# A change to a kernel

A Trainium2 kernel in Tile. Each change is traced through the code before it is run; then its result is given, and at the end why.

## The inputs

From the reference program:

~~~python
D_MODEL = 1024
BATCH = 1
SEQ = 1024
DEPTH = 2
GRID_W = 64
CTX_LEN = 256
N_GROUPS = 4
GROUP_W = D_MODEL // N_GROUPS
HEAD_DIM = 64
N_HEADS = GROUP_W // HEAD_DIM
NA_WIN_ROWS = 8
NA_WIN_COLS = 16
SGU_CHUNK = 128
DIFF_QK_DIM = HEAD_DIM // 2
ROPE_BASE = 10000.0
D_FF = 4 * D_MODEL
Q_BLOCK = 128
EPS = 1e-6
COL_FOURIER = 0
COL_NA = GROUP_W
COL_SGU = 4 * GROUP_W
COL_DIFF = 6 * GROUP_W
D_IN = 9 * GROUP_W
kernel_name = "hymba_style_fourier_na_sgu_diffattn_dit"
_drawn_inputs = setup_inputs
def setup_inputs(seed: int = 0) -> dict:
    key = jax.random.key(seed)
    ks = jax.random.split(key, 24)
    f32 = jnp.float32
    def nrm(k, shape, s):
        return jax.random.normal(k, shape, f32) * s
    return {
        "x": nrm(ks[0], (BATCH, SEQ, D_MODEL), 1.0),
        "c": nrm(ks[1], (BATCH, D_MODEL), 1.0),
        "ctx": nrm(ks[2], (BATCH, CTX_LEN, D_MODEL), 1.0),
        "c_ctx": nrm(ks[3], (D_MODEL,), 1.0),
        "ada_w": nrm(ks[4], (DEPTH, D_MODEL, 6 * D_MODEL), 0.5 * D_MODEL ** -0.5),
        "ada_b": nrm(ks[5], (DEPTH, 6 * D_MODEL), 0.01),
        "norm1_g": 1.0 + nrm(ks[6], (DEPTH, D_MODEL), 0.02),
        "norm2_g": 1.0 + nrm(ks[7], (DEPTH, D_MODEL), 0.02),
        "w_in": nrm(ks[8], (DEPTH, D_MODEL, D_IN), D_MODEL ** -0.5),
        "w_out": nrm(ks[9], (DEPTH, D_MODEL, D_MODEL), D_MODEL ** -0.5),
        "na_rpb": nrm(ks[10], (DEPTH, N_HEADS, 2 * NA_WIN_ROWS - 1, 2 * NA_WIN_COLS - 1), 0.1),
        "sgu_ln_g": 1.0 + nrm(ks[11], (DEPTH, GROUP_W), 0.02),
        "sgu_ln_b": nrm(ks[12], (DEPTH, GROUP_W), 0.02),
        "sgu_w": nrm(ks[13], (DEPTH, N_HEADS, SGU_CHUNK, SGU_CHUNK), SGU_CHUNK ** -0.5),
        "sgu_b": 1.0 + nrm(ks[14], (DEPTH, N_HEADS, SGU_CHUNK), 0.02),
        "diff_lq1": nrm(ks[15], (DEPTH, DIFF_QK_DIM), 0.1),
        "diff_lk1": nrm(ks[16], (DEPTH, DIFF_QK_DIM), 0.1),
        "diff_lq2": nrm(ks[17], (DEPTH, DIFF_QK_DIM), 0.1),
        "diff_lk2": nrm(ks[18], (DEPTH, DIFF_QK_DIM), 0.1),
        "diff_subln_g": 1.0 + nrm(ks[19], (DEPTH, HEAD_DIM), 0.02),
        "w_ff1": nrm(ks[20], (DEPTH, D_MODEL, D_FF), D_MODEL ** -0.5),
        "w_ff2": nrm(ks[21], (DEPTH, D_FF, D_MODEL), D_FF ** -0.5),
        "final_g": 1.0 + nrm(ks[22], (D_MODEL,), 0.02),
    }
def setup_inputs(seed=0):
    import zlib
    import numpy as np
    out = dict(_drawn_inputs(seed))
    spreads = {}
    factors = {'norm1_g': 8.0,
     'norm2_g': 4.533,
     'na_rpb': 41.314,
     'sgu_ln_g': 8.0,
     'sgu_ln_b': 8.0,
     'sgu_b': 8.0,
     'diff_lq1': 8.0,
     'diff_lk1': 8.0,
     'diff_lq2': 8.0,
     'diff_lk2': 8.0,
     'diff_subln_g': 64.0,
     'final_g': 8.069}
    for name, (base, spread) in spreads.items():
        noise = np.random.default_rng([zlib.crc32(name.encode()), seed]).standard_normal(out[name].shape)
        drawn = base * np.exp(spread * noise) if base else spread * noise
        out[name] = __import__('jax').numpy.asarray(drawn.astype(out[name].dtype))
    for name, factor in factors.items():
        out[name] = (out[name] * factor).astype(out[name].dtype)
    return out
~~~

## The kernel

This version passes the check below. Parts that the changes do not touch are left out, as marked.

~~~python
# ... lines 1 to 4 stand in the diff
import concourse.tile as tile
from concourse import mybir
from concourse._compat import with_exitstack
F32 = mybir.dt.float32
F32R = mybir.dt.float32r
I32 = mybir.dt.int32
ACTF = mybir.ActivationFunctionType
ALU = mybir.AluOpType
AX = mybir.AxisListType.X
PSUM = bass.MemoryType.PSUM
DRAM = bass.MemoryType.DRAM
P = 128
D = 1024
KT = 8
NX = 1024
NC = 256
NT = NX + NC
DEPTH = 2
EPS = 1e-6
GELU_A = 0.044715
# ... lines 25 to 46 stand in the diff
        return tp.tile(list(shape), dt, tag="t2k", name=name)
    def f2k(name, dt=F32, shape=(P, 512)):
        return tp.tile(list(shape), dt, tag="f2k", bufs=4, name=name)
    def acc(name="acc"):
        return pp.tile([P, 512], F32, tag="acc", bufs=2, name=name)
    def pvp(name="pv"):
        return pp.tile([P, 512], F32, tag="pv", bufs=1, name=name)
    def trp(name="tr"):
        return pp.tile([P, 512], F32, tag="tr", bufs=2, name=name)
    def sps(name="s"):
        return pp.tile([P, 512], F32, tag="s", bufs=3, name=name)
    ident = perm.tile([P, P], F32, name="ident")
    dma(out=ident, in_=T["ident"])
    swap = perm.tile([P, P], F32, name="swap")
    dma(out=swap, in_=T["swap"])
    ones = perm.tile([P, 2], F32, name="ones")
    V.memset(ones, 1.0)
    bones = perm.tile([P, 2], F32, name="bones")
    dma(out=bones, in_=T["bones"])
    def rsqrt(src, n, scale, name, eps=EPS):
        a = sp.tile([P, n], F32, tag=f"rs_a{n}", name="rs_a")
        y = sp.tile([P, n], F32, tag=f"rs_y{n}", name=name)
        u = sp.tile([P, n], F32, tag=f"rs_u{n}", name="rs_u")
        if eps == 0.0 and scale == 1.0:
            a = src
        else:
            V.tensor_scalar(out=a, in0=src, scalar1=scale, scalar2=eps, op0=ALU.mult, op1=ALU.add)
        V.tensor_scalar(out=y.bitcast(I32), in0=a.bitcast(I32), scalar1=-0.5,
                        scalar2=1597463007.0, op0=ALU.mult, op1=ALU.add)
        for _ in range(3):
            V.scalar_tensor_tensor(out=u, in0=y, scalar=-0.5, in1=y, op0=ALU.mult, op1=ALU.mult)
            V.tensor_tensor(out=u, in0=u, in1=a, op=ALU.mult)
            V.scalar_tensor_tensor(out=y, in0=u, scalar=1.5, in1=y, op0=ALU.add, op1=ALU.mult)
        return y
    def split(raw, hi, lo, eng=None):
        act(out=hi, in_=raw, func=ACTF.Copy)
        (eng or G).tensor_tensor(out=lo, in0=raw, in1=f(hi), op=ALU.subtract)
    def load_w(src, shape):
        raw = wp.tile(shape, F32, tag="wr", bufs=2, name="wr")
        hi = wp.tile(shape, F32R, tag="wh", bufs=2, name="wh")
        lo = wp.tile(shape, F32R, tag="wl", bufs=2, name="wl")
        dma(out=raw, in_=src)
        split(raw, hi, lo)
        return hi, lo
    def mm3(ps, wh, wl, rh, rl, ks, first=True, last=True):
        n = len(ks)
        for i, k in enumerate(ks):
            mm(ps, wh(k), rh(k), start=first and i == 0, stop=False)
            mm(ps, wh(k), rl(k), start=False, stop=False)
            mm(ps, wl(k), rh(k), start=False, stop=last and i == n - 1)
    def new_h(i, name):
        n = BLK[i][1]
        return (hp.tile([P, KT, n], F32R, tag=f"hh{i}", name=f"{name}h{i}"),
                hp.tile([P, KT, n], F32R, tag=f"hl{i}", name=f"{name}l{i}"))
    def inv_rms(x, n):
        ac = t2k("nacc")
        for k in range(KT):
            if k == 0:
                act(out=ac[:, :n], in_=x[:, 0, :], func=ACTF.Square)
            else:
                sq = t2k("nsq")
                act(out=sq[:, :n], in_=x[:, k, :], func=ACTF.Square)
                V.tensor_tensor(out=ac[:, :n], in0=ac[:, :n], in1=sq[:, :n], op=ALU.add)
# ... lines 110 to 115 left out
        for j in range(nt):
            mm(rb[:, j * P:(j + 1) * P], r[:, j:j + 1].to_broadcast([P, P]), ident, start=True, stop=True)
# ... lines 118 to 131 left out
    sc = perm.tile([P, KT, 2], F32, name="sc")
    dma(out=cT, in_=T["cT"])
    act(out=sc, in_=cT, func=ACTF.Tanh, scale=0.5)
    V.scalar_tensor_tensor(out=sc, in0=sc, scalar=1.0, in1=cT, op0=ALU.add, op1=ALU.mult)
    V.tensor_scalar(out=sc, in0=sc, scalar1=0.5, scalar2=None, op0=ALU.mult)
    scs = perm.tile([P, KT, 4], F32R, name="scs")
    act(out=scs[:, :, 0:2], in_=sc, func=ACTF.Copy)
    V.tensor_tensor(out=scs[:, :, 2:4], in0=sc, in1=f(scs[:, :, 0:2]), op=ALU.subtract)
    hot = perm.tile([P, 2, 2], F32, name="hot")
# ... lines 141 to 143 left out
    fold = perm.tile([4, 2], F32, name="fold")
    dma(out=fold, in_=T["fold"])
    adas = []
    for l in range(DEPTH):
        m = perm.tile([P, 48, 2], F32, name=f"ada{l}")
        b = perm.tile([P, 48], F32, name=f"adab{l}")
        g1 = perm.tile([P, KT], F32, name=f"n1g{l}")
        g2 = perm.tile([P, KT], F32, name=f"n2g{l}")
        dma(out=b, in_=T["ada_b"][l])
        dma(out=g1, in_=T["norm1_g"][l])
        dma(out=g2, in_=T["norm2_g"][l])
        adas.append((m, b, g1, g2))
    def ada_done(l, n, ps, rows, comb):
        m, b, _, _ = adas[l]
        row = f2k("adar")
        act(out=row[0:rows, :], in_=ps[0:rows, :], func=ACTF.Copy)
        tr = acc("adat")
        for j in range(4):
            mm(tr[:, 2 * j:2 * j + 2], row[0:rows, j * P:(j + 1) * P], comb, start=True, stop=True)
        V.tensor_tensor(out=m[:, 4 * n:4 * n + 4, :], in0=tr[:, 0:8].rearrange("p (j s) -> p j s", s=2),
                        in1=b[:, 4 * n:4 * n + 4].unsqueeze(2).to_broadcast([P, 4, 2]), op=ALU.add)
    def ada_first(n, tag):
        ps = acc("ada")
        wt = hp.tile([P, KT, 512], F32, tag=tag, name="adaw")
# ... lines 168 to 171 left out
        ada_done(0, n, ps, 2, ident[0:2, 0:2])
    def ada_slow(l, n):
        a = [f2k("aa") for _ in range(2)]
        for k in range(KT):
            raw = f2k("ar")
            dma(out=raw, in_=T["ada_w"][l, n, :, k, :])
            for z in range(2):
                if k == 0:
                    V.tensor_scalar(out=a[z], in0=raw, scalar1=sc[:, k, z:z + 1], scalar2=None, op0=ALU.mult)
                else:
                    V.scalar_tensor_tensor(out=a[z], in0=raw, scalar=sc[:, k, z:z + 1], in1=a[z],
                                           op0=ALU.mult, op1=ALU.add)
        return a
    def ada_sum(l, n, a):
# ... lines 186 to 188 left out
        ada_done(l, n, ps, 2, ident[0:2, 0:2])
    def ada_chunk(l, n):
        ps = acc("ada")
        for q in range(4):
            wh, wl = load_w(T["ada_w"][l, n, :, 2 * q:2 * q + 2, :], [P, 2, 512])
            for k in range(2):
                kk = 2 * q + k
                mm(ps[0:4, :], scs[:, kk, :], wh[:, k, :], start=kk == 0, stop=False)
                mm(ps[0:4, :], scs[:, kk, :], wl[:, k, :], start=False, stop=kk == KT - 1)
        ada_done(l, n, ps, 4, fold)
        yield 3.5
    def ada_scale(l, which):
        m, _, g1, g2 = adas[l]
        g = (g1, g2)[which]
        A = perm.tile([P, KT, 2], F32, name=f"A{l}{which}")
        o = 8 if which == 0 else 32
        V.scalar_tensor_tensor(out=A, in0=m[:, o:o + 8, :], scalar=1.0,
                               in1=g.unsqueeze(2).to_broadcast([P, KT, 2]), op0=ALU.add, op1=ALU.mult)
        return A
# ... lines 208 to 226 stand in the diff
        blocks_k = [0, 1, 2]
        def proj(mt, blocks, evac):
            wh, wl = load_w(T["w_inm"][l, mt], [P, KT, P])
            for i in blocks:
                n = BLK[i][1]
                ps = acc("pj")
                mm3(ps[:, :n], lambda k: wh[:, k, :], lambda k: wl[:, k, :],
                    lambda k: h[i][0][:, k, :], lambda k: h[i][1][:, k, :], range(KT))
                evac(i, ps[:, :n], n)
                yield 0.0102 * n
        def proj_v(g, ntt, evac):
            w = [load_w(T["w_inv"][l, g, q], [P, 4, 256]) for q in range(2)]
            for t0 in range(0, ntt, 2):
                ps = acc("pv")
                for t in (t0, t0 + 1):
                    i = min(t // 4, 2)
                    o = t * P - BLK[i][0]
                    pt = ps[:, (t - t0) * 256:(t - t0 + 1) * 256]
                    for k in range(KT):
                        wh, wl = w[k // 4]
                        a, b = h[i][0][:, k, o:o + P], h[i][1][:, k, o:o + P]
                        mm(pt, a, wh[:, k % 4, :], start=k == 0, stop=False)
                        mm(pt, a, wl[:, k % 4, :], start=False, stop=False)
                        mm(pt, b, wh[:, k % 4, :], start=False, stop=k == KT - 1)
                evac(t0, ps.rearrange("p (t c) -> p t c", t=2))
                yield 5.2
        return proj, proj_v
    def put_y(l, yd, ch0, nch, c0, n, hi, lo):
        dma(out=yd[0, ch0:ch0 + nch, c0:c0 + n], in_=f(hi))
        dma(out=yd[1, ch0:ch0 + nch, c0:c0 + n], in_=f(lo))
    def fourier(l, proj, bpool, yd):
        last = l == DEPTH - 1
        for mt in range(2):
            a = bpool.tile([P, NT], F32, tag="fs", bufs=3, name="aT")
# ... lines 261 to 263 left out
            yield from proj(mt, [0, 1] if last else [0, 1, 2], evac)
            bd = f2k("bd")
            dma(out=bd[:, 0:256], in_=T["bdcs"])
            bcos, bsin = bd[:, 0:P], bd[:, P:256]
            if not last:
                fourier_ctx(mt, a[:, NX:NT], bcos, bsin, yd, l)
                yield 2.0
            e = f2k("fe")
            o = f2k("fo")
            rev = a[:, 513:1024][:, ::-1]
            V.tensor_tensor(out=e[:, 1:512], in0=a[:, 1:512], in1=rev, op=ALU.add)
# ... lines 275 to 277 left out
            m2 = sp.tile([P, 2], F32, tag="m2", name="m2")
            V.tensor_reduce(out=m2, in_=e.rearrange("p (n t) -> p t n", t=2), axis=AX, op=ALU.add)
            m3 = sp.tile([P, 2], F32, tag="m3", name="m3")
            V.tensor_tensor(out=m3[:, 0:1], in0=m2[:, 0:1], in1=m2[:, 1:2], op=ALU.subtract)
            V.tensor_tensor(out=m3[:, 0:1], in0=m3[:, 0:1], in1=a[:, 512:513], op=ALU.add)
# ... lines 283 to 286 left out
            mid = sp.tile([P, 1], F32, tag="mid", name="mid")
            V.tensor_scalar(out=mid, in0=pm[:, 0:1], scalar1=1.0 / 256, scalar2=None, op0=ALU.mult)
            rr = f2k("rr", F32R)
# ... lines 290 to 292 left out
            alt = f2k("alt")
            dma(out=alt[0:1, :], in_=T["alt"])
            ah, al = f2k("alth", F32R), f2k("altl", F32R)
            split(alt[0:1, :], ah[0:1, :], al[0:1, :], V)
            t1 = None
            for which, (src, m) in enumerate(((e, bcos), (o, bsin))):
# ... lines 299 to 301 left out
                fc = bpool.tile([P, 2, 512], F32R, tag="fs", bufs=3, name="fc")
# ... lines 303 to 340 left out
        V.tensor_tensor(out=e[:, 1:128], in0=a[:, 1:128], in1=rev, op=ALU.add)
        V.tensor_copy(out=e[:, 0:1], in_=a[:, 0:1])
        V.tensor_tensor(out=o[:, 1:128], in0=a[:, 1:128], in1=rev, op=ALU.subtract)
# ... lines 344 to 351 left out
        V.tensor_tensor(out=lo[:, 0:256], in0=pc[:, 0:256], in1=f(hi)[:, 0:256], op=ALU.subtract)
        act(out=hi[0:1, 256:384], in_=pc[0:1, 256:384], func=ACTF.Copy)
        V.tensor_tensor(out=lo[0:1, 256:384], in0=pc[0:1, 256:384], in1=f(hi)[0:1, 256:384], op=ALU.subtract)
# ... lines 355 to 366 left out
        V.tensor_tensor(out=yl[:, 0:256], in0=ps[:, 0:256], in1=f(yh)[:, 0:256], op=ALU.subtract)
# ... lines 368 to 371 left out
        V.scalar_tensor_tensor(out=q[:, :n], in0=q[:, :n], scalar=1.0 / GELU_A, in1=ps, op0=ALU.add, op1=ALU.mult)
        act(out=q[:, :n], in_=q[:, :n], func=ACTF.Tanh, scale=GELU_A * GELU_B)
        u = f2k(name)
        V.scalar_tensor_tensor(out=u[:, :n], in0=q[:, :n], scalar=1.0, in1=ps, op0=ALU.add, op1=ALU.mult)
        return u
    def sgu(l, proj, proj_v, bpool, yd):
        last = l == DEPTH - 1
# ... lines 379 to 384 left out
        dma(out=sw, in_=T["sgu_w"][l])
# ... lines 386 to 388 left out
        dma(out=lg, in_=T["sgu_ln_g"][l:l + 1, :].to_broadcast([P, 256]))
        dma(out=lb, in_=T["sgu_ln_b"][l:l + 1, :].to_broadcast([P, 256]))
        vn = [bpool.tile([P, 5, 256], F32, tag="fs", bufs=3, name="vn") for _ in range(2)]
        def evac_v(t0, ps):
            u = gelu2(ps.rearrange("p t c -> p (t c)"), 512, "gv").rearrange("p (t c) -> p t c", t=2)
            st = sp.tile([P, 2, 6], F32, tag="bst", name="bst")
# ... lines 395 to 412 left out
        def evac_u(mt):
            def ev(i, ps, n):
# ... lines 415 to 431 left out
                put_y(l, yd, 512 + mt * P, P, BLK[i][0], n, hi[:, :n], lo[:, :n])
            return ev
        for mt in range(2):
            yield from proj(6 + mt, [0, 1] if last else [0, 1, 2], evac_u(mt))
    SC = 32.0 ** -0.5
    BP = [None]
    def evac_vtok(dst, t2k):
        def ev(t0, ps):
            for j in range(2):
                v = t2k("vt", F32R)
                vv = v.rearrange("p (h z d) -> p h z d", h=4, z=2)
                s = ps[:, j, :].rearrange("p (h d) -> p h d", h=4)
                act(out=vv[:, :, 0, :], in_=s, func=ACTF.Copy)
                V.tensor_tensor(out=vv[:, :, 1, :], in0=s, in1=f(vv[:, :, 0, :]), op=ALU.subtract)
                t = t0 + j
                dma(out=dst[t * P:(t + 1) * P].rearrange("t h c -> t (h c)"), in_=f(v))
        return ev
    def diff_scratch(l):
        return dram([2, 256, NT], f"dq{l}"), dram([2, 256, NT], f"dk{l}"), dram([NT, 4, P], f"dv{l}")
    def diff_proj(l, proj, mt, dq, dk):
        last = l == DEPTH - 1
        def evac(dst, isq):
            def ev(i, ps, n):
                o = BLK[i][0]
                if i == 2:
                    hi = f2k("dh", F32R)
                    lo = f2k("dl", F32R)
                    c = SC if isq else 1.0
                    act(out=hi[:, :n], in_=ps, func=ACTF.Copy, scale=c)
                    V.scalar_tensor_tensor(out=lo[:, :n], in0=ps, scalar=c, in1=f(hi)[:, :n],
                                           op0=ALU.mult, op1=ALU.subtract)
                else:
                    raw = f2k("draw")
                    act(out=raw, in_=ps, func=ACTF.Copy)
                    cs = [f2k("cs") for _ in range(2)]
                    for z in range(2):
                        dma(out=cs[z], in_=T["rope"][0 if isq else 1, i, :, z, :])
                    pr = acc("dsw")
                    mm(pr, swap, raw, start=True, stop=True)
                    G.tensor_tensor(out=raw, in0=raw, in1=cs[0], op=ALU.mult)
                    V.tensor_tensor(out=cs[1], in0=pr, in1=cs[1], op=ALU.mult)
                    V.tensor_tensor(out=raw, in0=raw, in1=cs[1], op=ALU.add)
                    hi = f2k("dh", F32R)
                    lo = f2k("dl", F32R)
                    split(raw, hi, lo, V)
                dma(out=dst[0, mt * P:(mt + 1) * P, o:o + n], in_=f(hi)[:, :n])
                dma(out=dst[1, mt * P:(mt + 1) * P, o:o + n], in_=f(lo)[:, :n])
            return ev
        yield from proj(10 + mt, [0, 1, 2], evac(dk, False))
        yield from proj(8 + mt, [0, 1] if last else [0, 1, 2], evac(dq, True))
    def lam_of(l):
# ... lines 483 to 489 left out
        V.tensor_tensor(out=pr, in0=wv[:, :, 0, :], in1=wv[:, :, 1, :], op=ALU.mult)
        s = sp.tile([P, 2], F32, tag="lams", name="lams")
        V.tensor_reduce(out=s, in_=pr, axis=AX, op=ALU.add)
        act(out=s, in_=s, func=ACTF.Exp)
        nl = perm.tile([P, 1], F32, name=f"nlam{l}")
        V.tensor_tensor(out=nl, in0=s[:, 1:2], in1=s[:, 0:1], op=ALU.subtract)
        V.tensor_scalar(out=nl, in0=nl, scalar1=lam_init, scalar2=None, op0=ALU.subtract)
        gd = perm.tile([P, 1], F32, name=f"dg{l}")
        for e in range(2):
            dma(out=gd[64 * e:64 * e + 64, :], in_=T["diff_subln_g"][l])
        V.tensor_scalar(out=gd, in0=gd, scalar1=1.0 - lam_init, scalar2=None, op0=ALU.mult)
        return nl, gd
    def pt_pair():
        return (BP[0].tile([P, 512], F32R, tag="pth", bufs=3, name="pth"),
                BP[0].tile([P, 512], F32R, tag="ptl", bufs=3, name="ptl"))
    def transposes(srcs, dst=None):
# ... lines 506 to 512 stand in the diff
        return h, lo
    def row_stats(n, tag):
        return sp.tile([P, n], F32, tag=tag, name=tag)
    def rep_rows(t, hl, r0, nrow, c0, n):
        b = t[hl, r0:r0 + nrow, c0:c0 + n]
        return bass.AP(tensor=b.tensor, offset=b.offset, ap=[[0, 2], [NT, nrow], [1, n]])
    def both_parts(t, r0, nrow, c0, n):
        b = t[0, r0:r0 + nrow, c0:c0 + n]
        return bass.AP(tensor=b.tensor, offset=b.offset, ap=[[256 * NT, 2], [NT, nrow], [1, n]])
    def diff_attn(l, dq, dk, dv, bpool, yd, nl, gd):
        last = l == DEPTH - 1
        blks = [0, 1] if last else [0, 1, 2]
        ntt = 8 if last else 10
        def unit(qs, ks, qo, kcs, s1):
            E = []
            nk = len(kcs)
            sm = row_stats(2 * nk, f"sm{nk}").rearrange("p (a c) -> p a c", a=2)
            for a in range(2):
                e = bpool.tile([P, NT], F32, tag="e", bufs=4, name="e")
                mx = row_stats(nk, f"mx{nk}")
                pss = []
                for ci, (c0, n) in enumerate(kcs):
# ... lines 535 to 537 left out
                    pss.append(ps)
                nm = row_stats(1, "nm")
                V.tensor_reduce(out=nm, in_=mx, axis=AX, op=ALU.max, negate=True)
                for ci, (c0, n) in enumerate(kcs):
                    act(out=e[:, c0:c0 + n], in_=pss[ci][:, :n], func=ACTF.Exp, bias=nm, accum_out=sm[:, a, ci:ci + 1])
                E.append(e)
            r = row_stats(2, "dr")
            V.tensor_reduce(out=s1, in_=sm, axis=AX, op=ALU.add)
            V.reciprocal(out=r[:, 1:2], in_=s1[:, 1:2])
            V.tensor_scalar(out=r[:, 1:2], in0=r[:, 1:2], scalar1=s1[:, 0:1], scalar2=nl, op0=ALU.mult, op1=ALU.mult)
            c0 = kcs[0][0]
            c1 = kcs[-1][0] + kcs[-1][1]
            V.scalar_tensor_tensor(out=E[1][:, c0:c1], in0=E[1][:, c0:c1], scalar=r[:, 1:2], in1=E[0][:, c0:c1],
                                   op0=ALU.mult, op1=ALU.add)
            return E[1]
        ob = s1 = None
        for hd in range(4):
            par = hd % 2
            if par == 0:
                ob = bpool.tile([P, NT], F32, tag="o", name="o")
                s1 = sp.tile([P, 10, 2, 2], F32, tag="s1", name="s1")
            ks = []
            for a in range(2):
                r0 = hd * 64 + a * 32
                k = bpool.tile([P, NT], F32R, tag="st", bufs=4, name="dks")
                for z in range(2):
                    dma(out=f(k)[64 * z:64 * z + 64, :], in_=rep_rows(dk, z, r0, 32, 0, NT))
                ks.append(k)
            vd = bpool.tile([P, 10, P], F32R, tag="st", bufs=4, name="dvs")
            dma(out=f(vd), in_=dv[:, hd, :].rearrange("(t p) e -> p t e", p=P))
            for i in blks:
                o, n = BLK[i]
                qs = []
                for a in range(2):
                    r0 = hd * 64 + a * 32
                    q = bpool.tile([P, 512], F32R, tag="q", bufs=4, name="dqs")
                    for z in range(2):
                        dma(out=f(q)[64 * z:64 * z + 64, :n], in_=both_parts(dq, r0, 32, o, n))
                    qs.append(q)
# ... lines 577 to 629 left out
    def na_proj(l, proj, proj_v, nq, nk, nv):
        last = l == DEPTH - 1
        yield from proj_v(0, 10, evac_vtok(nv, f2k))
        def evac(mt, dst, isq):
            def ev(i, ps, n):
                o = BLK[i][0]
                hi = f2k("nh", F32R)
                lo = f2k("nl", F32R)
                c = 0.125 if isq else 1.0
                if isq and i < 2:
                    src = ps.rearrange("p (j c q) -> p c j q", j=8, c=4)[:, :, :, ::-1]
                    dh = hi.rearrange("p (c j q) -> p c j q", c=4, j=8)
                    dl = lo.rearrange("p (c j q) -> p c j q", c=4, j=8)
                    for c4 in range(4):
                        act(out=dh[:, c4], in_=src[:, c4], func=ACTF.Copy, scale=c)
                        V.scalar_tensor_tensor(out=dl[:, c4], in0=src[:, c4], scalar=c, in1=f(dh[:, c4]),
                                               op0=ALU.mult, op1=ALU.subtract)
                else:
                    act(out=hi[:, :n], in_=ps, func=ACTF.Copy, scale=c)
                    V.scalar_tensor_tensor(out=lo[:, :n], in0=ps, scalar=c, in1=f(hi)[:, :n],
                                           op0=ALU.mult, op1=ALU.subtract)
                dma(out=dst[0, mt * P:(mt + 1) * P, o:o + n], in_=f(hi)[:, :n])
                dma(out=dst[1, mt * P:(mt + 1) * P, o:o + n], in_=f(lo)[:, :n])
            return ev
        for mt in range(2):
            yield from proj(2 + mt, [0, 1] if last else [0, 1, 2], evac(mt, nq, True))
            yield from proj(4 + mt, [0, 1, 2], evac(mt, nk, False))
# ... lines 657 to 665 left out
        V.tensor_tensor(out=yl3, in0=src, in1=f(yh3), op=ALU.subtract)
        return yh, yl
    def na_attn(l, nq, nk, nv, bpool, yd):
        last = l == DEPTH - 1
# ... lines 670 to 674 left out
        dma(out=padd.rearrange("h r c -> (h r) c"), in_=pad_s)
# ... lines 676 to 680 left out
        for hd in range(4):
# ... lines 682 to 698 left out
            for j in range(8):
                base = padd[hd, 7 - j:23 - j, :]
# ... lines 701 to 714 left out
            for c in range(4):
# ... lines 716 to 733 left out
                for half in range(2):
                    V.tensor_tensor_reduce(out=E[:, half, 0:384], in0=sl[half],
                                           in1=bt[half][:, VAR[c]].rearrange("p a b -> p (a b)"), scale=1.0,
                                           scalar=mc[:, half:half + 1], op0=ALU.add, op1=ALU.max,
                                           accum_out=m[:, half:half + 1])
# ... lines 739 to 741 left out
                for half in range(2):
                    act(out=E[:, half, 384:640], in_=pc[:, half * 256:(half + 1) * 256], func=ACTF.Exp,
                        bias=nm[:, half:half + 1], accum_out=sm[:, half, 0:1])
                    act(out=E[:, half, 0:384], in_=E[:, half, 0:384], func=ACTF.Exp,
                        bias=nm[:, half:half + 1], accum_out=sm[:, half, 1:2])
                r = row_stats(2, "nrr")
                V.tensor_tensor(out=r, in0=sm[:, :, 0], in1=sm[:, :, 1], op=ALU.add)
# ... lines 749 to 752 left out
                PTh, PTl = (bpool.tile([P, NT], F32R, tag="st", bufs=4, name="npt") for _ in range(2))
# ... lines 754 to 765 left out
                for z, y in enumerate(na_out(pso, rs, True)):
                    dma(out=yd[z, 256 + hd * 64:256 + hd * 64 + 64, 0:NX].rearrange("d (r c) -> d r c", c=64)
# ... lines 768 to 770 left out
            if not last:
                pc = acc("nsc")
                E = bpool.tile([P, 2, 640], F32, tag="e", bufs=4, name="ne")
# ... lines 774 to 781 left out
                for t in range(2):
                    act(out=E[:, t, 0:256], in_=pc[:, t * 256:(t + 1) * 256], func=ACTF.Exp, bias=nm[:, t:t + 1],
                        accum_out=sm[:, t:t + 1])
# ... lines 785 to 796 left out
                    mm(dst, vc[:, t, 64:128], H[:, sl_], start=False, stop=t == 1)
                yh, yl = na_out(pso, rs, False)
                put_y(l, yd, 256 + hd * 64, 64, NX, NC, yh[rs, 0:256], yl[rs, 0:256])
    fg = perm.tile([P, KT], F32, name="fg")
    dma(out=fg, in_=T["final_g"])
    def final(xt, o, n):
        rb = inv_rms(xt, n)
        for k in range(KT):
            u = t2k("ou")
            V.tensor_tensor(out=u, in0=xt[:, k, :], in1=rb, op=ALU.mult)
# ... lines 807 to 813 stand in the diff
    def load_x(i):
        for z in range(2):
            dma(out=x[i][:, 4 * z:4 * z + 4, :], in_=T["xin"][:, 4 * z:4 * z + 4, BLK[i][0]:BLK[i][0] + BLK[i][1]])
    for n in (2, 3, 0, 1):
        ada_first(n, ("hh0", "hl0", "hh1", "hl1")[n])
        if n == 3:
            load_x(0)
    load_x(1)
    load_x(2)
    A1 = ada_scale(0, 0)
    h = [norm(x[i], i, A1, adas[0][0][:, 0:8, :]) for i in range(3)]
# ... lines 825 to 847 stand in the diff
        x = [None] * 3
        hn = [None] * 3
        A2 = ada_scale(l, 1)
        for i in (0, 2, 1):
            if i in blocks:
                x[i] = new_x(i, dpl)
        for grp in groups:
            y = {}
            for i in grp:
                o, n = BLK[i]
                yh, yl = new_h(i, "y")
                for z, t in enumerate((yh, yl)):
                    for kk in range(4):
                        dma(out=f(t)[:, 2 * kk:2 * kk + 2, :],
                            in_=yd[z, 256 * kk:256 * kk + 256, o:o + n].rearrange("(k p) t -> p k t", p=P))
                y[i] = (yh, yl)
            for mt in range(KT):
                wh, wl = load_w(T["w_out"][l, mt], [P, KT, P])
                for i in grp:
# ... lines 867 to 873 left out
                    V.scalar_tensor_tensor(out=x[i][:, mt, :], in0=ps[:, :n], scalar=m[:, 16 + mt, s:s + 1],
                                           in1=xo[:, :n], op0=ALU.mult, op1=ALU.add)
# ... lines 876 to 887 left out
        def ff2(c, mp, blks, hh, hl):
            w = load_w(T["w_ff2"][l, c, mp], [P, 2, 4, P])
            for e in range(2):
                mt = 2 * mp + e
                for i in blks:
# ... lines 893 to 897 left out
                    V.scalar_tensor_tensor(out=x[i][:, mt, :], in0=ps[:, :n], scalar=m[:, 40 + mt, s:s + 1],
                                           in1=x[i][:, mt, :], op0=ALU.mult, op1=ALU.add)
        first_order = [[0], [1]] if last else [[0, 2], [1]]
        for c in range(8):
            hh = dpl.tile([P, 4, NT], F32R, tag="hidh", name="hidh")
            hl = dpl.tile([P, 4, NT], F32R, tag="hidl", name="hidl")
# ... lines 904 to 909 left out
            else:
                if not last and c < 7:
# ... lines 912 to 915 left out
                if not last and c < 7:
                    ada_sum(l + 1, 2 * c - 2, a_)
            if c < 7:
                if not last and c > 0:
# ... lines 920 to 922 left out
                if not last and c > 0:
                    ada_sum(l + 1, 2 * c - 1, a_)
            else:
                h = [None] * 3
                if not last:
                    A1 = ada_scale(l + 1, 0)
                for i in blocks:
                    o, n = BLK[i]
                    for mp in range(4):
                        ff2(c, mp, [i], hh, hl)
                    if last:
                        final(x[i], o, n)
                        continue
# ... lines 936 to 941 stand in the diff
    c = {}
    c["ident"] = np.eye(P, dtype=np.float32)
    c["fold"] = np.concatenate([np.eye(2), np.eye(2)]).astype(np.float32)
    c["swap"] = np.eye(P, dtype=np.float32)[np.arange(P) ^ 8]
    c["bones"] = np.kron(np.eye(2), np.ones((64, 1))).astype(np.float32)
    k = np.arange(64)
    a = 2 * np.pi * ((k[:, None] * k[None, :]) % 64) / 64
    bc = np.kron(np.eye(2), np.cos(a))
    bs = np.kron(np.eye(2), np.sin(a))
    c["bdcs"] = np.concatenate([bc, bs], 1).astype(np.float32)
    n = np.arange(512)
    a = 2 * np.pi * ((n[:, None] * n[None, :]) % 1024) / 1024
    t = np.stack([np.cos(a), np.sin(a)]) / 256
    c["trig"] = np.ascontiguousarray(t.reshape(2, 2, 2, P, 512).transpose(0, 1, 3, 2, 4)).astype(np.float32)
    c["alt"] = ((-1.0) ** n / 256).astype(np.float32)[None]
    n = np.arange(128)
    k = np.arange(256)
# ... lines 959 to 964 left out
    tok = np.arange(NX)
    inv = np.float32(10000.0) ** (-np.arange(8, dtype=np.float32) / np.float32(8))
# ... lines 967 to 969 left out
    ch = np.arange(P)
    ax, pr, fr = (ch // 16) % 2, (ch // 8) % 2, ch % 8
    ct = cos[:, ax, fr].T
    st = sin[:, ax, fr].T * np.where(pr == 0, -1.0, 1.0).astype(np.float32)[:, None]
    sc = np.float32(32.0 ** -0.5)
    r = np.stack([np.stack([ct * sc, st * sc]), np.stack([ct, st])])
    r = r.reshape(2, 2, P, 2, 512).transpose(0, 3, 2, 1, 4)
    c["rope"] = np.ascontiguousarray(r).astype(np.float32)
    mk = np.zeros((2, P, 3, 12, 32), np.float32)
    for half in range(2):
        for v, (kc0, qc0) in enumerate(((0, 0), (8, 16), (32, 48))):
            qr = half * 8 + np.arange(8)
            qc = qc0 + np.arange(16)
            kr = half * 4 + np.arange(12)
            kc = kc0 + np.arange(32)
# ... lines 985 to 990 left out
            mk[half, :, v] = np.where(ok, 0.0, NEG).reshape(P, 12, 32)
    c["mask"] = mk
    return c
def kernel(**inputs):
    import numpy as np
    import concourse.bacc as _bacc
    import concourse.tile as _tile
    from concourse import mybir as _mybir
    from concourse.bass_utils import run_bass_kernel_spmd as _run
    def con(a):
        return np.ascontiguousarray(a)
    I = {k: np.asarray(v) for k, v in inputs.items()}
    A = dict(_constants())
    xt = np.concatenate([I["x"][0], I["ctx"][0]], 0)
    A["xin"] = con(xt.T.reshape(KT, P, NT).transpose(1, 0, 2))
    A["cT"] = con(np.concatenate([I["c"], I["c_ctx"][None]], 0).T.reshape(KT, P, 2).transpose(1, 0, 2))
    A["ada_w"] = con(I["ada_w"].reshape(DEPTH, KT, P, 12, 512).transpose(0, 3, 2, 1, 4))
    A["ada_b"] = con(I["ada_b"].reshape(DEPTH, 48, P).transpose(0, 2, 1))
    for nm in ("norm1_g", "norm2_g"):
        A[nm] = con(I[nm].reshape(DEPTH, KT, P).transpose(0, 2, 1))
    A["final_g"] = con(I["final_g"].reshape(KT, P).T)
    w = I["w_in"]
    cols = [w[:, :, 128 * i:128 * i + 128] for i in (0, 1, 2, 3, 4, 5, 8, 9, 12, 13, 14, 15)]
    A["w_inm"] = con(np.stack(cols, 1).reshape(DEPTH, 12, KT, P, P).transpose(0, 1, 3, 2, 4))
    cols = [w[:, :, c:c + 256] for c in (768, 1280, 2048)]
    A["w_inv"] = con(np.stack(cols, 1).reshape(DEPTH, 3, 2, 4, P, 256).transpose(0, 1, 2, 4, 3, 5))
# ... lines 1017 to 1029 left out
    T = {k: nc.dram_tensor(f"in_{k}", v.shape, _mybir.dt.from_np(v.dtype), kind="ExternalInput").ap()
# ... lines 1031 to 1037 left out
~~~

## The check

Each version is built for the chip and then run in the instruction-level simulator with its race detector on. The run must end, and the outputs must be finite and agree with the reference within bounds. A version can fail by a data race, a semaphore race, a deadlock, NaN or inf, wrong values, a read of memory that it has not written, or a refusal by the build. The simulator fills memory that was never written with NaN and refuses most reads of bytes that still belong to an earlier tile. Tile gives a tile its slot at its first write; tiles of one tag take their slots in the order in which the code first writes them, while other ready work may be reordered; a deadlock over slots is found when the kernel is built.

## Change 1, to the kernel above

~~~diff
--- before.py
+++ after.py
@@ -1,4 +1,4 @@
-import itertools
+import heapq
 import math
 from contextlib import ExitStack
 import concourse.bass as bass
@@ -25,22 +25,246 @@
 GELU_B = math.sqrt(2.0 / math.pi)
 BLK = [(0, 512), (512, 512), (1024, 256)]
 NEG = -1.0e30
-FILL = (11, 9.5)
+class Plan:
+    LAT = 0.13
+    def __init__(self, tc):
+        self.tc, self.nc = tc, tc.nc
+        self.rank = 0
+        self.ops = []
+        self.done = 0
+        self.hist = {}
+        self.tiles = {}
+        self.tags = {}
+        self.masks = {}
+        self.free = {}
+        self.idle = []
+        self.dma_free = 0.0
+    def pool(self, pool):
+        plan = self
+        class Pool:
+            @staticmethod
+            def tile(shape, dt, tag=None, bufs=None, name=None):
+                kw = {} if bufs is None else {"bufs": bufs}
+                if tag is not None:
+                    kw["tag"] = tag
+                t = pool.tile(shape, dt, name=name, **kw)
+                n = bufs if bufs is not None else pool.bufs
+                key = (pool.name, pool.id, tag if tag is not None else t.tensor.name)
+                plan.tiles[t.tensor.name] = [key, 0, None, 0.0, [], t.space == DRAM]
+                q = plan.tags.setdefault(key, [n, [], 0, 0.0])
+                q[1].append(t.tensor.name)
+                return t
+        return Pool
+    def mask(self, a):
+        if a.space == PSUM:
+            return 1
+        key = (a.tensor.name, a.offset, a.ap)
+        m = self.masks.get(key)
+        if m is not None:
+            return m
+        import numpy as np
+        dims = list(a.ap)
+        size = 1
+        for n in a.tensor.shape:
+            size *= n
+        if a.space == DRAM:
+            quads, off, gran = [0], a.offset, 64
+        else:
+            width = size // a.tensor.shape[0]
+            (_, n), dims = dims[0], dims[1:]
+            p0, off = divmod(a.offset, width)
+            quads = range(p0 // 32, (p0 + n - 1) // 32 + 1)
+            gran = max(1, width // 128)
+            size = width
+        idx = np.array([off])
+        for st, n in dims:
+            if st and n > 1:
+                idx = (idx[:, None] + st * np.arange(n)[None, :]).reshape(-1)
+                if n > 64 or len(idx) > 4096:
+                    idx = np.unique(idx // gran) * gran if st == 1 else idx
+        part = 0
+        for g in np.unique(idx // gran).tolist():
+            part |= 1 << g
+        w = size // gran + 1
+        m = 0
+        for q in quads:
+            m |= part << (q * w)
+        self.masks[key] = m
+        return m
+    def engine(self, name):
+        plan, eng = self, getattr(self.nc, name)
+        class Engine:
+            def __getattr__(self, method):
+                fn = getattr(eng, method)
+                def record(*args, **kw):
+                    plan.add(name, method, fn, args, kw)
+                return record
+        return Engine()
+    def add(self, eng, method, fn, args, kw):
+        outs = [kw[k] for k in ("out", "accum_out") if kw.get(k) is not None]
+        ins = [v for k, v in kw.items() if k not in ("out", "accum_out") and isinstance(v, bass.AP)]
+        rest = list(args)
+        if not outs or method in ("matmul", "transpose"):
+            outs.append(rest.pop(0))
+        ins += [v for v in rest if isinstance(v, bass.AP)]
+        i = len(self.ops)
+        deps = set()
+        used = []
+        for aps, w in ((outs, True), (ins, False)):
+            for a in aps:
+                name = a.tensor.name
+                if name not in self.tiles:
+                    continue
+                t = self.tiles[name]
+                if name not in used:
+                    used.append(name)
+                    t[1] += 1
+                m = self.mask(a)
+                h = self.hist.setdefault(name, [])
+                for j, hm, hw in h:
+                    if (w or hw) and hm & m and j != i:
+                        deps.add(j)
+                if w:
+                    h[:] = [e for e in h if e[1] & ~m]
+                h.append((i, m, w))
+        self.ops.append([eng, fn, args, kw, deps, used, self.rank, self.cost(eng, method, outs, ins, kw), 0.0, method])
+    def cost(self, eng, method, outs, ins, kw):
+        def width(a):
+            n = 1
+            for _, k in a.ap[1:]:
+                n *= k
+            return n
+        n = max(width(a) for a in outs + ins)
+        if eng == "tensor":
+            n = width(outs[0])
+            c = 1 if ins[0].dtype == F32R else 2 if method == "transpose" else 4
+            return max(n, 64) * c / 2400.0
+        if eng == "sync":
+            b = 4
+            for _, k in outs[0].ap:
+                b *= k
+            return b
+        if eng == "scalar":
+            return 0.053 + n / 1200.0 + (0.15 if kw.get("accum_out") is not None else 0.0)
+        if eng == "vector":
+            return 0.065 + n / 960.0
+        return 0.1 + n / 470.0
+    def flush(self):
+        ops, base = self.ops, self.done
+        n = len(ops)
+        left, succ, ready = {}, {}, {}
+        tiles, tags = self.tiles, self.tags
+        waiting = {}
+        engines = ("tensor", "vector", "scalar", "gpsimd", "sync")
+        future = {e: [] for e in engines}
+        avail = {e: [] for e in engines}
+        def allocate(key):
+            q = tags[key]
+            while q[2] < q[0] and q[1]:
+                t = q[1].pop(0)
+                q[2] += 1
+                tiles[t][2] = q[3]
+                for i in waiting.pop(t, ()):
+                    settle(i, q[3])
+        def settle(i, t):
+            ready[i] = max(ready[i], t)
+            left[i] -= 1
+            if left[i] == 0:
+                heapq.heappush(future[ops[i][0]], (ready[i], i))
+        pend = {}
+        for i in range(base, n):
+            for t in ops[i][5]:
+                pend[t] = pend.get(t, 0) + 1
+        def release(t):
+            q = tags[tiles[t][0]]
+            if q[1]:
+                q[2] -= 1
+                q[3] = max(q[3], tiles[t][3])
+                allocate(tiles[t][0])
+            else:
+                self.idle.append(t)
+        idle, self.idle = self.idle, []
+        for t in idle:
+            if t not in pend:
+                release(t)
+        for key in tags:
+            allocate(key)
+        for i in range(base, n):
+            o = ops[i]
+            left[i] = 1
+            ready[i] = 0.0
+            for j in o[4]:
+                if j >= base:
+                    left[i] += 1
+                    succ.setdefault(j, []).append(i)
+                else:
+                    ready[i] = max(ready[i], ops[j][8])
+            for t in o[5]:
+                if tiles[t][2] is None:
+                    left[i] += 1
+                    waiting.setdefault(t, []).append(i)
+                else:
+                    ready[i] = max(ready[i], tiles[t][2])
+            settle(i, 0.0)
+        order = []
+        while len(order) < n - base:
+            best = None
+            for e in engines:
+                f = self.free.get(e, 0.0)
+                if avail[e]:
+                    s = f
+                elif future[e]:
+                    s = max(f, future[e][0][0])
+                else:
+                    continue
+                if best is None or s < best[0]:
+                    best = (s, e)
+            s, e = best
+            while future[e] and future[e][0][0] <= s:
+                _, i = heapq.heappop(future[e])
+                heapq.heappush(avail[e], (ops[i][6], i))
+            _, i = heapq.heappop(avail[e])
+            o = ops[i]
+            if e == "sync":
+                self.free[e] = s + 0.06
+                self.dma_free = max(self.dma_free, s) + max(0.3, o[7] / 180e3)
+                end = self.dma_free + 1.9
+            else:
+                end = s + o[7]
+                self.free[e] = end
+            o[8] = end + self.LAT
+            order.append(i)
+            for k in succ.get(i, ()):
+                settle(k, end if e == "tensor" and ops[k][0] == "tensor" else o[8])
+            for t in o[5]:
+                pend[t] -= 1
+                tl = tiles[t]
+                tl[3] = max(tl[3], o[8])
+                if pend[t] == 0:
+                    release(t)
+        for i in order:
+            o = ops[i]
+            ins = o[1](*o[2], **o[3])
+            self.tc.keep_in_program_order(ins)
+            o[1] = o[2] = o[3] = None
+        self.done = n
 @with_exitstack
 def backbone(ctx: ExitStack, tc: tile.TileContext, T: dict, out: bass.AP):
     nc = tc.nc
-    perm = ctx.enter_context(tc.tile_pool(name="perm", bufs=1))
-    wp = ctx.enter_context(tc.tile_pool(name="wp", bufs=1))
-    tp = ctx.enter_context(tc.tile_pool(name="tp", bufs=4))
-    sp = ctx.enter_context(tc.tile_pool(name="sp", bufs=2))
-    hp = ctx.enter_context(tc.tile_pool(name="hp", bufs=1))
-    dp = ctx.enter_context(tc.tile_pool(name="dp", bufs=1, space=DRAM))
-    pp = ctx.enter_context(tc.tile_pool(name="pp", bufs=2, space=PSUM))
-    mm = nc.tensor.matmul
-    act = nc.scalar.activation
-    V = nc.vector
-    G = nc.gpsimd
-    dma = nc.sync.dma_start
+    S = Plan(tc)
+    perm = S.pool(ctx.enter_context(tc.tile_pool(name="perm", bufs=1)))
+    wp = S.pool(ctx.enter_context(tc.tile_pool(name="wp", bufs=1)))
+    tp = S.pool(ctx.enter_context(tc.tile_pool(name="tp", bufs=4)))
+    sp = S.pool(ctx.enter_context(tc.tile_pool(name="sp", bufs=2)))
+    hp = S.pool(ctx.enter_context(tc.tile_pool(name="hp", bufs=1)))
+    dp = S.pool(ctx.enter_context(tc.tile_pool(name="dp", bufs=1, space=DRAM)))
+    pp = S.pool(ctx.enter_context(tc.tile_pool(name="pp", bufs=2, space=PSUM)))
+    PE = S.engine("tensor")
+    mm = PE.matmul
+    act = S.engine("scalar").activation
+    V = S.engine("vector")
+    G = S.engine("gpsimd")
+    dma = S.engine("sync").dma_start
     def f(t):
         return t.bitcast(F32)
     def t2k(name, dt=F32, shape=(P, 512)):
@@ -208,19 +432,12 @@
     def dram(shape, name):
         return dp.tile(shape, F32, name=name)
     xd = dram([P, KT, NX], "xd")
-    def drain(g):
-        for _ in g:
-            pass
-    def mix(main, filler, rate):
-        due = 0.0
-        for u in main:
-            due += u * rate
-            while due > 0:
-                c = next(filler, None)
-                if c is None:
-                    break
-                due -= c
-        drain(filler)
+    def run(rank, *gens):
+        S.rank = rank
+        for g in gens:
+            for _ in g:
+                pass
+        S.rank = 0
     def projections(l, h, bpool):
         last = l == DEPTH - 1
         blocks_q = [0, 1] if last else [0, 1, 2]
@@ -506,7 +723,7 @@
         w = len(srcs) * P
         tr = trp("tp")
         for j, s in enumerate(srcs):
-            nc.tensor.transpose(tr[:, j * P:(j + 1) * P], s, ident)
+            PE.transpose(tr[:, j * P:(j + 1) * P], s, ident)
         h, lo = dst or pt_pair()
         act(out=h[:, :w], in_=tr[:, :w], func=ACTF.Copy)
         V.tensor_tensor(out=lo[:, :w], in0=tr[:, :w], in1=f(h)[:, :w], op=ALU.subtract)
@@ -807,7 +1024,7 @@
             act(out=u, in_=u, func=ACTF.Identity, scale=fg[:, k:k + 1])
             dma(out=out[:, k, o:o + n], in_=u)
     pool_d = tc.tile_pool(name="dpool0", bufs=1)
-    dpl = pool_d.__enter__()
+    dpl = S.pool(pool_d.__enter__())
     def new_x(i, dpl):
         return dpl.tile([P, KT, BLK[i][1]], F32, tag=f"x{i}", name=f"x{i}")
     x = [new_x(i, dpl) for i in range(3)]
@@ -825,23 +1042,26 @@
     for l in range(DEPTH):
         last = l == DEPTH - 1
         m = adas[l][0]
+        S.flush()
         pool_d.__exit__(None, None, None)
         yd = dram([2, D, NT], f"yd{l}")
-        with tc.tile_pool(name=f"bpool{l}", bufs=1) as bpool:
+        with tc.tile_pool(name=f"bpool{l}", bufs=1) as bpool_:
+            bpool = S.pool(bpool_)
             proj, proj_v = projections(l, h, bpool)
             BP[0] = bpool
             nl, gd = lam_of(l)
             dq, dk, dv = diff_scratch(l)
             nq, nk, nv = na_scratch(l)
-            drain(proj_v(2, 10, evac_vtok(dv, f2k)))
-            drain(diff_proj(l, proj, 0, dq, dk))
-            fill = [diff_proj(l, proj, 1, dq, dk), fourier(l, proj, bpool, yd), sgu(l, proj, proj_v, bpool, yd),
-                    na_proj(l, proj, proj_v, nq, nk, nv)]
-            mix(diff_attn(l, dq, dk, dv, bpool, yd, nl, gd), itertools.chain(*fill), FILL[0] if not last else FILL[1])
-            fill = [ada_chunk(0, n) for n in range(4, 12)] if l == 0 else []
-            mix(na_attn(l, nq, nk, nv, bpool, yd), itertools.chain(*fill), 1.6)
+            run(0, proj_v(2, 10, evac_vtok(dv, f2k)), diff_proj(l, proj, 0, dq, dk))
+            run(1, diff_attn(l, dq, dk, dv, bpool, yd, nl, gd))
+            run(2, diff_proj(l, proj, 1, dq, dk), fourier(l, proj, bpool, yd), sgu(l, proj, proj_v, bpool, yd),
+                na_proj(l, proj, proj_v, nq, nk, nv))
+            run(3, na_attn(l, nq, nk, nv, bpool, yd))
+            if l == 0:
+                run(4, *(ada_chunk(0, n) for n in range(4, 12)))
+            S.flush()
         pool_d = tc.tile_pool(name=f"dpool{l + 1}", bufs=1)
-        dpl = pool_d.__enter__()
+        dpl = S.pool(pool_d.__enter__())
         blocks = [0, 1] if last else [0, 1, 2]
         groups = [[0], [1]] if last else [[0, 2], [1]]
         x_in = xd if last else T["xin"]
@@ -936,6 +1156,7 @@
                     if i < 2:
                         dma(out=xd[:, :, o:o + n], in_=x[i])
                     h[i] = norm(x[i], i, A1, adas[l + 1][0][:, 0:8, :])
+    S.flush()
     pool_d.__exit__(None, None, None)
 def _constants():
     import numpy as np
~~~

### Trace

**Step 1. The diff in order.**
- Import: `itertools` becomes `heapq`.
- Constants: `FILL` goes and class `Plan` arrives. It records calls, computes dependencies and slot order, and issues everything in `flush`.
- `backbone`: pools `perm`, `wp`, `tp`, `sp`, `hp`, `dp`, `pp` are wrapped, and engine calls go through `S.engine(...)`.
- `drain`/`mix` become `run(rank, *gens)`.
- `transposes` uses `PE.transpose`.
- `dpl` and `bpool` are wrapped, with `S.flush()` before each pool closes.
- Layer body: `diff_attn`, the fill list, `na_attn` and `ada_chunk` become a series of `run` calls with ranks 0 to 4. DRAM tiles `dq`, `dk`, `dv`, `nq`, `nk`, `nv`, `yd` are involved.

**Step 2. Import and removed names.** `itertools.chain` and `FILL` were used only in the replaced body among the printed lines. `heapq` is used in `flush`. Nothing printed still names the removed helpers.

**Step 3. `Plan.add` and operands.** For `mm(ps, wh(k), rh(k), start=..., stop=...)` no `out` keyword exists, so `outs.append(rest.pop(0))` takes `ps`, and the other two become inputs. For `act(..., bias=nm, accum_out=...)`, `accum_out` is an output and `bias` an input. For `V.memset(ones, 1.0)` the first positional is the output. Reads of `T[...]` are skipped by `if name not in self.tiles`, which is right for inputs that the kernel never writes. Are dependencies lost by `h[:] = [e for e in h if e[1] & ~m]`? Only entries wholly covered by the new write go, and the new write already depends on each of them wherever either is a write. That closes by transitivity.

**Step 4. Masks.** Can a DRAM mask miss an overlap? `gran = 64` elements, and indices are reduced to granules at the end. For `dk` of shape `[2, 256, 1280]`, `dst[0, mt*P:(mt+1)*P, o:o+n]` covers rows 128·mt to 128·mt+127. One row is 20 granules, and the starts 0, 512 and 1024 all fall on granules. The `rep_rows` pattern `[[0, 2], [NT, 32], [1, 1280]]` skips the step-0 dim, giving 32 full rows. SBUF masks go by quadrant and rounded column, which overstates overlap but does not drop it. The reversed view has a negative step, and its offset is the high end, so the indices stay in range. No missed edge is seen.

**Step 5. Slots inside `flush`.** Could the plan run out of ready work, so that `s, e = best` fails? `allocate` hands out slots in creation order. The tightest printed tag is `f2k`, with 4 slots, in `fourier`: `bd`, `fe`, `fo`, `rr`, `alt`, `alth`, `altl` come to seven. `split` needs `alt`, `alth` and `altl` together while `bd`, `e` and `o` are still read by the loop after it. Lines 299 to 301, which use `src` and `m`, are left out. If they are matmuls into an `acc` tile they do not need `alth`, so the dataflow order may run them first and release `e`, `o` and `bd`. The base version, with the same tag and count, depends on such reordering too. This stays open only as far as the unseen lines go.

A second place is `rsqrt`: with `eps == 0.0 and scale == 1.0` the tile `rs_a` is created and never used. In `Plan` it takes a slot that no operation releases. This blocks only if used and unused calls share one `n` after two unused ones. The calls are left out, so no verdict rests here.

**Step 6. The layer body, by hand.** Take layer 0.

`run(0, proj_v(2, 10, evac_vtok(dv, f2k)), diff_proj(l, proj, 0, dq, dk))` records writes of all `dv`, and of `dk` and `dq` rows 0 to 127 in both halves.

`run(1, diff_attn(...))` then exhausts the generator: `for g in gens: for _ in g: pass`. All four heads are recorded before anything else.

`run(2, diff_proj(l, proj, 1, dq, dk), ...)` records the writes of rows 128 to 255 only afterwards.

**Step 7. Do heads 2 and 3 need those rows?** In `diff_attn`, `r0 = hd * 64 + a * 32`.
- `hd=0`: r0 is 0 and 32, written by mt 0.
- `hd=1`: r0 is 64 and 96, which ends at row 127, written by mt 0.
- `hd=2`: r0 is 128 and 160.
- `hd=3`: r0 is 192 and 224, which ends at row 255.

The loads `dma(out=f(k)[64 * z:64 * z + 64, :], in_=rep_rows(dk, z, r0, 32, 0, NT))` for `hd=2` read rows 128 to 191 of `dk`. `both_parts(dq, r0, 32, o, n)` reads the same rows of `dq`. The only printed writer of those rows is `diff_proj` with `mt=1`.

**Step 8. Does the planner move the write ahead of the read?** Ranks only order ready operations. The dependencies are formed in `add` from the history at that moment: `if (w or hw) and hm & m and j != i: deps.add(j)`. When the `hd=2` read is recorded, `hist` of `dk` holds the mt 0 writes, whose masks cover other granules, and the head 0 and 1 reads. No producer edge arises. When the mt 1 write is recorded later it finds the read overlapping and is made to depend on it. The plan therefore forces read before write, the reverse of the data flow, on every schedule. `flush` emits `order`, and `keep_in_program_order` is called on each instruction. Tile sees the same order, so its own tracking too yields a write after a read.

**Step 9. Did the old code avoid this?** Yes: `mix` advanced the chained filler, with `diff_proj(l, proj, 1, ...)` first, at rate 11 between the yields of `diff_attn`. That put the mt 1 writes into the trace ahead of head 2. The new `run` has no interleaving.

**Step 10. What the bytes hold.** `dq0` and `dk0` are fresh `dp` tiles with one buffer and names of their own, so no earlier content stands there. The first `hd=2` load reads never-written DRAM. Its values would go on through the scores, `Exp` and `put_y`, so NaN would follow if the read itself were let through. Layer 1 repeats it with `dq1` and `dk1`.

**Step 11. Other places.** `na_proj` is recorded in rank 2 and `na_attn` in rank 3, so `nq`, `nk` and `nv` are produced first. `dv` is complete from rank 0. `ada_chunk` is recorded before the `flush` that precedes `ada_scale(l, 1)`. `yd` is written before the output projection reads it. Each of these has its producer recorded first.

**Step 12. Weighing.** The certain fault is the read of rows 128 to 255 of `dk` and `dq` before `diff_proj` with `mt=1` writes them. NaN is its consequence and ranks second. A planner stall over slots is possible only through unseen lines. The forecast is a failure by a read of memory that was never written.

Verdict before the run: it reads memory that it has not written, or goes out of bounds (chance of passing: 4 in 100).

### Result

The version produced NaN or inf.

~~~text
NonfiniteError: dk0_482 has 81920 nan elements, 100%
~~~

## Trying a fix

Steps 7 and 8 found this. `dk0` is layer 0's `dk`. The 81920 NaN elements, 100%, equal 2 × 32 × 1280, one whole `rep_rows` load, as for `hd=2`. A repair must record `diff_proj` with `mt=1` before the `hd=2` loads of `diff_attn`, for `dq` and `dk` in both layers.

~~~diff
--- before.py
+++ after.py
@@ -1054,6 +1054,7 @@
             nq, nk, nv = na_scratch(l)
             run(0, proj_v(2, 10, evac_vtok(dv, f2k)), diff_proj(l, proj, 0, dq, dk))
+            run(2, diff_proj(l, proj, 1, dq, dk))
             run(1, diff_attn(l, dq, dk, dv, bpool, yd, nl, gd))
-            run(2, diff_proj(l, proj, 1, dq, dk), fourier(l, proj, bpool, yd), sgu(l, proj, proj_v, bpool, yd),
+            run(2, fourier(l, proj, bpool, yd), sgu(l, proj, proj_v, bpool, yd),
                 na_proj(l, proj, proj_v, nq, nk, nv))
             run(3, na_attn(l, nq, nk, nv, bpool, yd))
~~~

With the writes of rows 128 to 255 recorded first, `add` gives the loads of heads 2 and 3 edges from them, whatever the ranks. The new recording order also moves the projection's `f2k`, `acc` and weight tiles ahead in their tags, but it allocates no extra tile. The build got through both layers before, so a slot stall is unlikely. A fault later than head 2, not yet reached by the simulator, is the main remaining risk. Chance of passing: 82 in 100.

The patched version passed the check.

The pass confirms that recording the `mt=1` writes ahead of `diff_attn` is enough in both layers; the patched version was not run on a chip. It cures the fault: the edges now run from write to read. The call keeps rank 2, and no part of the change is given up. The forecast's "`f2k`, `acc` and weight tiles ahead in their tags" is not borne out by the printed lines: printed `diff_attn` calls none of `f2k`, `acc` and `load_w`, so a move in those tags would need a call in its left-out lines.

## Why change 1 failed

The deciding rule is in the code of the change: `Plan.add` takes dependencies only from operations already in `hist`, so recording order fixes the direction of an edge, and a rank only chooses among ready operations. Before the change, the `mix` filler was what placed these writes in the trace. A chip would be harmed too, since heads 2 and 3 would use whatever DRAM held (not run).

The trace in hindsight. Steps 6 to 8 decided it and hold, and step 10 named the first `hd=2` load. The run reported the fault as NaN, where step 12 put a never-written read first and said NaN "ranks second". The row ranges, the 20 granules per row and the seven `f2k` tiles recount correctly.

Step 5 rested on left-out lines. Its two doubts, the `f2k` slots and the unused `rs_a`, also stand in the patched version, which builds and runs, so neither stalls there. Step 9's "ahead of head 2" rested on `diff_attn` yields that are left out; the earlier kernel's pass supports it.

To carry over. When interleaved generators are replaced by whole passes recorded in sequence, list for each pass the scratch rows it reads and check that their writes are recorded before those reads, in an earlier pass or earlier in the same one. A priority rank cannot create a dependency that the recording order has missed.
